# A change to a kernel

A Trainium2 kernel in raw Bass. Each change is traced through the code before it is run; then its result is given, and at the end why.

## The inputs

From the reference program:

~~~python
D_MODEL = 1024
BATCH = 1
SEQ = 256
DEPTH = 2
POOL_WINDOWS = (2, 4, 8, 16)
POOL_WIDTH = 512
POOL_GROUP = POOL_WIDTH // len(POOL_WINDOWS)
N_HEADS = 8
HEAD_DIM = 64
ATTN_WIDTH = N_HEADS * HEAD_DIM
MOBA_BLOCK = 256
MOBA_TOP_K = 3
Q_CHUNK = 64
ROPE_THETA = 10000.0
N_BRANCH = 2
IN_WIDTH = POOL_WIDTH + 3 * ATTN_WIDTH + N_BRANCH * D_MODEL
D_FF = 2816
EPS = 1e-6
NEG = -1e30
GDN_HEADS = 4
GDN_DK = 128
GDN_DV = 128
GDN_CONV = 4
GDN_CHUNK = 64
RET_HEADS = 4
RET_DK = 64
RET_DV = 128
RET_CHUNK = 64
DIL_HEADS = 4
DIL_DH = 128
DIL_PATTERNS = ((128, 1), (512, 4), (2048, 16))
DIFF_HEADS = 4
DIFF_DK = 64
DIFF_DV = 128
Q_BLOCK = 128
GDN_QK_W = GDN_HEADS * GDN_DK
GDN_V_W = GDN_HEADS * GDN_DV
GDN_CONV_W = 2 * GDN_QK_W + GDN_V_W
RET_QK_W = RET_HEADS * RET_DK
RET_V_W = RET_HEADS * RET_DV
IN0_SPLITS = (GDN_CONV_W, GDN_V_W, GDN_HEADS, GDN_HEADS, RET_QK_W, RET_QK_W, RET_V_W, RET_V_W)
IN0_W = sum(IN0_SPLITS)
MIX0_W = GDN_V_W + RET_V_W
def setup_inputs(seed=0):
    out = dict(first_inputs(seed))
    for name, value in second_inputs(seed + 1).items():
        if name != "x":
            out[name + "_2"] = value
    return out
def setup_inputs(seed=0):
    import zlib
    import numpy as np
    out = dict(_drawn_inputs(seed))
    spreads = {}
    factors = {'q_norm': 3.072,
     'k_norm': 2.902,
     'l0_ffn1_norm_2': 6.898,
     'l0_mix_norm_2': 3.474,
     'l0_gdn_norm_2': 8.0,
     'l0_ffn2_norm_2': 8.0,
     'l1_ffn1_norm_2': 8.0,
     'l1_mix_norm_2': 15.443,
     'l1_lambda_q1_2': 3.592,
     'l1_lambda_k1_2': 7.087,
     'l1_lambda_k2_2': 8.0,
     'l1_diff_norm_2': 200.0,
     'l1_ffn2_norm_2': 31.612,
     'final_norm_2': 24.286}
    for name, (base, spread) in spreads.items():
        noise = np.random.default_rng([zlib.crc32(name.encode()), seed]).standard_normal(out[name].shape)
        drawn = base * np.exp(spread * noise) if base else spread * noise
        out[name] = jnp.asarray(drawn.astype(out[name].dtype))
    for name, factor in factors.items():
        out[name] = (out[name] * factor).astype(out[name].dtype)
    return out
~~~

## The kernel

This version passes the check below. Parts that the changes do not touch are left out, as marked.

~~~python
from contextlib import ExitStack
import math
from concourse import mybir
F32 = mybir.dt.float32
F32R = mybir.dt.float32r
ALU = mybir.AluOpType
ACT = mybir.ActivationFunctionType
AX_X = mybir.AxisListType.X
P = 128
SEQ = 256
TT = SEQ // P
D = 1024
KT = D // P
DFF = 2816
LAMBDA_INIT = 0.8 - 0.6 * math.exp(-0.3)
DIL_SCALE = 128 ** -0.5
MIX_FLOATS = 21760
CH = 256
NCH = DFF // CH
EPS = 1e-6
NEG = -1e30
PIECE = 2048
SLOTS = 3
FIRST_ORDER = (0, 2, 1, 3)
# ... lines 25 to 29 left out
NORMED = {"ffn": 0, "pool_attn": 0, "delta_ret": 1, "dil_diff": 0}
# ... lines 31 to 35 left out
TURNS = {"ffn": 1, "pool_attn": 2, "delta_ret": 1, "dil_diff": 1}
PRODUCTS = {"ffn": 1, "pool_attn": 3, "delta_ret": 1, "dil_diff": 1}
# ... lines 38 to 44 left out
PIECES = {"ffn": 3 * NCH, "pool_attn": 24, "delta_ret": 18, "dil_diff": 16}
def build(nc, program, t):
    n_pieces = sum(PIECES[kind] for kind in program)
    first_piece = starts(program, PIECES)
    turn0 = starts(program, TURNS)
    out0 = starts(program, PRODUCTS)
# ... lines 51 to 59 left out
    with ExitStack() as ctx:
        def sb(name, shape, dt=F32):
            return ctx.enter_context(nc.sbuf_tensor(name, shape, dt))
        def sem(name):
            return ctx.enter_context(nc.semaphore(name))
        bank = [ctx.enter_context(nc.psum_tensor(f"bank{i}", [P, 512], F32)) for i in range(8)]
        w_raw = [sb(f"w_raw{s}", [P, PIECE]) for s in range(SLOTS)]
        w_hi = [sb(f"w_hi{s}", [P, PIECE], F32R) for s in range(SLOTS)]
        w_lo = [sb(f"w_lo{s}", [P, PIECE], F32R) for s in range(SLOTS)]
        x = sb("x", [P, TT, D])
        xn = sb("xn", [P, TT, D])
        gain = sb("gain", [P, (len(program) + 1) * KT])
        ident = sb("ident", [P, P])
        minus_half = sb("minus_half", [P, 16])
        stat = sb("stat", [P, 3, TT])
        xt_hi = sb("xt_hi", [P, KT, SEQ], F32R)
        xt_lo = sb("xt_lo", [P, KT, SEQ], F32R)
# ... lines 77 to 82 left out
        mix = sb("mix", [P, MIX_FLOATS])
        expsum = sb("expsum", [P, 2, TT, 8])
        negmax = sb("negmax", [P, 2, TT])
        hstat = sb("hstat", [P, 3, 16])
        def carve(sizes):
            parts, at = {}, 0
            for name, size in sizes.items():
                parts[name] = mix[:, at:at + size]
                at += size
            assert at <= MIX_FLOATS, at
            return parts
        landed = [sem(f"weights_landed{s}") for s in range(SLOTS)]
        hi_done = sem("hi_done")
        lo_done = sem("lo_done")
        used = sem("piece_used")
# ... lines 98 to 103 stand in the diff
        table_loaded = sem("act_table_loaded")
        cq_steps = sem("cq_rotation_steps")
        cq_ready = sem("cq_rotated")
        first_lo = sem("first_piece_lo")
        merged_ready = sem("branches_merged")
        id_in = sem("ident_in")
        gain_in = sem("gain_in")
        x_ready = sem("x_ready")
        ss_done = sem("squares_summed")
        xn_ready = sem("xn_ready")
        xt_done = sem("xt_transposed")
        xt_hi_done = sem("xt_hi_done")
        xt_lo_done = sem("xt_lo_done")
# ... lines 117 to 125 left out
        stored = sem("stored")
        params_in = sem("mixer_params_in")
# ... lines 128 to 167 left out
        mean_ready = sem("mean_square_ready")
        rstd_ready = sem("rstd_ready")
        half_ready = sem("minus_half_ready")
        block = ctx.enter_context(nc.Block())
        norms = len(program) + 1
        normed0 = starts(program, NORMED)
        late = [not NORMED[kind] for kind in program] + [False]
        def params_at(k):
            return 16 * sum(N_PARAMS[kind] for kind in program[:k + 1])
        def steps_of(p, first, shift):
            return [2 * (p - first) + tt + shift for tt in range(TT) if p >= first - 1 and 2 * (p - first) + tt + shift >= 0]
        def place(turn, j):
            return j if turn else FIRST_ORDER.index(j)
# ... lines 181 to 195 left out
        def psum3(b, k):
            return bank[b][:, :].rearrange("p (k q) -> p k q", k=k)
# ... lines 198 to 213 left out
        at_m = mats(xn[:, 0, :])
        qk_m = mats(xn[:, 1, :])
# ... lines 216 to 224 left out
        def _(sp):
            def load_x(j):
                tt, cols = j // 2, slice((j % 2) * 512, (j % 2 + 1) * 512)
                sp.dma_start(x[:, tt, cols], t["x"][tt * P:(tt + 1) * P, cols]).then_inc(x_in[j], 16)
            load_x(FIRST_ORDER[0])
            for q in range(4):
                sp.dma_start(w_raw[0][:, q * 512:(q + 1) * 512], t["weights"][0][:, q * 512:(q + 1) * 512]).then_inc(first_landed[q], 16)
            for j in FIRST_ORDER[1:]:
                load_x(j)
            for s in range(1, SLOTS):
                sp.dma_start(w_raw[s][:, :], t["weights"][s]).then_inc(landed[s], 16)
            rounds = n_pieces // SLOTS
            with sp.Fori(1, rounds) as i:
                for s in range(SLOTS):
                    sp.wait_ge(lo_done, i * SLOTS + (s + 1 - SLOTS))
                    sp.dma_start(w_raw[s][:, :], t["weights"][i * SLOTS + s]).then_inc(landed[s], 16)
            for m in range(rounds * SLOTS, n_pieces):
# ... lines 242 to 251 stand in the diff
                pool.wait_ge(mean_ready, TT * k + tt + 1)
                nc.gpsimd.tensor_tensor(stat[:, 2, tt:tt + 1], stat[:, 1, tt:tt + 1], minus_half[:, 0:1], ALU.pow).then_inc(rstd_ready, 1)
            pool.dma_start(gain[:, KT:], t["gains"][:, KT:]).then_inc(gain_in, 16)
            pool.memset(minus_half[:, :], -0.5).then_inc(half_ready, 1)
            pool.wait_ge(half_ready, 1)
            def head_rstd(i, n, at=0):
                pool.wait_ge(hmean_ready, i + 1)
                nc.gpsimd.tensor_tensor(hstat[:, 2, at:at + n], hstat[:, 1, at:at + n], minus_half[:, 0:n], ALU.pow).then_inc(hrstd_ready, 1)
            def load_pool_attn(i):
                for name in A_PARAMS:
                    src = t["a_" + name][i] if name in ("pool_w", "pool_scale", "qk_norm") else t["a_" + name]
                    pool.dma_start(A[name], src.to_broadcast([P, 128]) if name == "qk_norm" else src).then_inc(params_in, 16)
                for tt in range(TT):
                    pool.dma_start(tok(A["gates"])[:, tt, :], t["a_b_gate"][i].to_broadcast([P, 2048])).then_inc(params_in, 16)
            def rotate_cq(k):
# ... lines 267 to 275 left out
                nc.gpsimd.tensor_tensor(q, q, rot, ALU.add).then_inc(cq_ready, 1)
            def load_dil_diff():
                for name in B_PARAMS:
                    src = t["b_" + name]
                    pool.dma_start(B[name], src.to_broadcast([P, src.shape[1]]) if src.shape[0] == 1 else src).then_inc(params_in, 16)
            def load_delta_ret():
                for name in G_PARAMS:
                    src = t["g_" + name]
                    pool.dma_start(G[name], src.to_broadcast([P, src.shape[1]]) if src.shape[0] == 1 else src).then_inc(params_in, 16)
                for c in ct:
                    pool.dma_start(c[:, :, 0:3], t["g_zeros"].rearrange("p (c q) -> p c q", c=4)).then_inc(params_in, 16)
# ... lines 287 to 309 left out
            def load_params(k):
                kind = program[k] if k < len(program) else "ffn"
# ... lines 312 to 315 left out
                    load_dil_diff()
                    zero_other_head(B)
                if kind == "delta_ret":
                    load_delta_ret()
                if kind != "ffn":
# ... lines 321 to 334 stand in the diff
                    head_rstd(head_norm0[k] + 1, 16)
                if program[k] == "dil_diff":
                    rotate_cq(k)
                    for h in range(4):
                        head_rstd(head_norm0[k] + h, 2, 2 * h)
                if program[k] == "delta_ret":
                    delta_ret(k)
        @block.scalar
# ... lines 343 to 349 stand in the diff
                            hi_done if q == 3 else first_hi, 1)
                    return
                if m == 1:
                    act.wait_ge(landed[1], 16)
                    nc.scalar.activation(w_hi[1][:, 0:1024], w_raw[1][:, 0:1024], ACT.Copy).then_inc(second_hi, 1)
                    nc.scalar.activation(w_hi[1][:, 1024:2048], w_raw[1][:, 1024:2048], ACT.Copy).then_inc(hi_done, 1)
                    return
                act.wait_ge(landed[s], landed_count(m, s))
                if not first_in_slot:
                    act.wait_ge(used, m + (1 - SLOTS))
                nc.scalar.activation(w_hi[s][:, :], w_raw[s][:, :], ACT.Copy).then_inc(hi_done, 1)
            def landed_count(m, s):
                return 16 * (m // SLOTS + (1 if s else 0))
            def squares(k):
                for tt in range(TT):
                    if k == 0:
                        act.wait_ge(x_in[2 * tt], 16)
                        act.wait_ge(x_in[2 * tt + 1], 16)
                    else:
                        act.wait_ge(x_ready, 4 * (k - 1) + 2 * tt + 2)
                    nc.scalar.activation(xn[:, tt, :], x[:, tt, :], ACT.Square,
                                         accum_out=stat[:, 0, tt:tt + 1]).then_inc(ss_done, 1)
            def xt_high(turn, norm=None, halves=range(4)):
                for j in halves:
                    tt, g = j // 2, j % 2
                    act.wait_ge(xt_done, 4 * turn + place(turn, j) + 1)
                    toks = slice(tt * P, (tt + 1) * P)
                    if norm is None:
                        nc.scalar.activation(xt_hi[:, 4 * g:4 * g + 4, toks], psum3(4 + j, 4), ACT.Copy).then_inc(xt_hi_done, 1)
                        continue
                    for q in range(4):
# ... lines 381 to 386 stand in the diff
                def gates(c):
                    for tt in range(TT):
                        if tt == 0:
                            act.wait_ge(up_done, c + (NCH * f + 1))
                        else:
                            act.wait_ge(used, base + 2 if isinstance(c, int) and c == 0 else c * SLOTS + (base + 1))
                        b = bank[tt if isinstance(c, int) and c == 0 else 4 + tt]
                        nc.scalar.activation(gate[:, tt, :], b[:, 0:CH], ACT.Silu, scale=stat[:, 2, tt:tt + 1]).then_inc(gate_ready, 1)
                def ht_high(c):
# ... lines 396 to 398 left out
                    else:
                        act.wait_ge(hid_turned, c + (NCH - 2) * f)
                        act.wait_ge(used, c * SLOTS + (base + 2))
                    src = bank[6][:, :] if by_pe else hid_t
                    nc.scalar.activation(hidden_parts(c)[0], src.rearrange("p (k q) -> p k q", k=2),
                                         ACT.Copy).then_inc(ht_hi_done, 1)
# ... lines 405 to 411 left out
                def ahead(m, j, c):
# ... lines 413 to 419 left out
                    act.wait_ge(used, c * SLOTS + (base - 1 + j + 1 - SLOTS))
                    nc.scalar.activation(w_hi[s][:, :], w_raw[s][:, :], ACT.Copy).then_inc(hi_done, 1)
                split_hi(base + 2, (base + 2) % SLOTS, base + 2 < SLOTS)
                act.wait_ge(rstd_ready, TT * (k + 1))
# ... lines 424 to 435 left out
            def chunk_tile(k, j, tt, skipped):
                if tt == 0:
                    act.wait_ge(proj_done, chunk0[k] + j + 1 - skipped)
                else:
                    act.wait_ge(used, first_piece[k] + 2 * j + 2)
            def take(k, j, dst, func=ACT.Copy, skipped=0):
                if j == 0:
                    act.wait_ge(rstd_ready, TT * (k + 1))
                for tt in range(TT):
                    chunk_tile(k, j, tt, skipped)
                    nc.scalar.activation(dst[:, tt, :], bank[2 * (j % 2) + tt][:, :], func,
                                         scale=stat[:, 2, tt:tt + 1] if late[k] else 1.0).then_inc(act_evac, 1)
            def exp_map(g, i):
                act.wait_ge(max_ready, g + 1)
                pr = A["probs"][:, (g % 2) * 384:(g % 2) * 384 + 384]
                for tt, cols in enumerate((slice(0, P), slice(P, 3 * P))):
                    ins = nc.scalar.activation(pr[:, cols], pr[:, cols], ACT.Exp, bias=negmax[:, g % 2, tt:tt + 1],
                                               accum_out=expsum[:, 0, tt, i:i + 1])
                ins.then_inc(exp_done, 1)
            def take_probs(g):
# ... lines 456 to 458 left out
                nc.scalar.activation(A["probs_t"][:, (g % 2) * 384:(g % 2) * 384 + 384], bank[6][:, 0:384], ACT.Copy).then_inc(pt_ready, 1)
            def pair_high(src, dst):
                nc.scalar.activation(dst[0], psum3(src, 2), ACT.Copy).then_inc(bt_hi_done, 1)
            def bt_high(src, scale=None):
                for b in range(2):
                    for r in range(2):
                        ins = nc.scalar.activation(bt_hi[:, 2 * b + r, :], psum3(src + b, 2)[:, r, :], ACT.Copy,
                                                   scale=1.0 if scale is None else scale[:, 2 * b + r:2 * b + r + 1])
                ins.then_inc(bt_hi_done, 1)
            def pool_attn(k, i):
                n0, e0, g0 = first_piece[k], evac0[k], map0[k]
                u, q, kk, v = (tok(A[name]) for name in ("u", "q", "k", "v"))
                for p in range(PIECES["pool_attn"]):
# ... lines 472 to 474 left out
                    if p == 3:
                        take(k, 1, q)
                        act.wait_ge(act_evac, e0 + 4)
                        nc.scalar.activation(A["sq"], A["q"], ACT.Square).then_inc(hsq_done, 1)
# ... lines 479 to 482 left out
                    if p == 5:
# ... lines 484 to 486 left out
                        nc.scalar.activation(A["sq"], A["k"], ACT.Square).then_inc(hsq_done, 1)
                        act.wait_ge(params_in, params_at(k))
# ... lines 489 to 516 left out
            def delta_ret(k):
                n0 = first_piece[k]
                gates, e4 = G["gates"], G["e4"]
                def take_channels(i):
# ... lines 521 to 528 left out
                    for c in range(4):
                        ins = nc.scalar.activation(co[i % 2][:, c, :], psum3(b0 + c // 2, 2)[:, c % 2, :], ACT.Copy,
                                                   scale=G["conv"][:, (4 * i + c) * 4 + 3:(4 * i + c) * 4 + 4])
# ... lines 532 to 539 left out
                def square_heads(i):
# ... lines 541 to 543 left out
                    for n in range(8):
                        ins = nc.scalar.activation(G["rg"][:, n * P:(n + 1) * P], psum3(4 + n // 4, 4)[:, n % 4, :], ACT.Square,
                                                   accum_out=hstat[:, 0, n:n + 1])
# ... lines 547 to 557 left out
                def square_output(tt):
                    act.wait_ge(M["o_done"], 2 * tt + 2)
                    for h in range(4):
                        junk = G["rv"][:, (4 * tt + h) * P:(4 * tt + h + 1) * P]
                        ins = nc.scalar.activation(junk, psum3(6 + tt, 4)[:, h, :], ACT.Square,
                                                   accum_out=hstat[:, 0, 4 * tt + h:4 * tt + h + 1])
# ... lines 564 to 701 left out
            def turned_q_by_head(c, b0, bufs, phase):
                act.wait_ge(q_zeroed, phase)
                act.wait_ge(qkt_done, c + 1)
                for name, rows in (("qa", slice(0, 64)), ("qb", slice(64, P))):
                    for b in range(2):
                        ins = nc.scalar.activation(bufs[name][rows, b * 512:(b + 1) * 512], bank[b0 + b][rows, :], ACT.Copy)
                ins.then_inc(qkt_ready, 1)
            def turned_qk(c, name, b0, bufs=A):
                act.wait_ge(qkt_done, c + 1)
                for b in range(2):
                    ins = nc.scalar.activation(bufs[name][:, b * 512:(b + 1) * 512], bank[b0 + b][:, :], ACT.Copy)
# ... lines 713 to 715 left out
            for k, kind in enumerate(program):
                if k == 0:
                    act.dma_start(ident[:, :], t["ident"]).then_inc(id_in, 16)
                    act.dma_start(gain[:, 0:KT], t["gains"][:, 0:KT]).then_inc(first_gain_in, 16)
                    act.wait_ge(half_ready, 1)
                    nc.scalar.activation(hstat[:, 0, :], minus_half[:, :], ACT.Copy).then_inc(table_loaded, 1)
                    act.wait_ge(first_gain_in, 16)
                    xt_high(0, 0, FIRST_ORDER[:1])
                    split_hi(0, 0, True)
                    xt_high(0, 0, FIRST_ORDER[1:])
                    split_hi(1, 1, True)
                    squares(0)
                elif late[k]:
                    if k == 1:
                        act.wait_ge(gain_in, 16)
                    xt_high(turn0[k], k)
                    squares(k)
                else:
                    squares(k)
                    xt_high(turn0[k], k)
                if kind == "ffn":
                    ffn(f, k)
                    f += 1
                if kind == "pool_attn":
                    pool_attn(k, seen[kind])
                    seen[kind] += 1
                if kind == "dil_diff":
# ... lines 743 to 749 stand in the diff
            def link(ins):
                steps[0] += 1
                ins.then_inc(dve_step, 1)
# ... lines 753 to 761 stand in the diff
                if isinstance(m, int) and m == 1:
                    for h in range(2):
                        part = slice(h * 1024, (h + 1) * 1024)
                        dve.wait_ge(hi_done if h else second_hi, 2 if h else 1)
                        nc.vector.tensor_tensor(w_lo[1][:, part], w_raw[1][:, part], w_hi[1][:, part].bitcast(F32),
                                                ALU.subtract).then_inc(lo_done if h else second_lo, 1)
                    return
                dve.wait_ge(hi_done, m + 1)
                nc.vector.tensor_tensor(w_lo[s][:, :], w_raw[s][:, :], w_hi[s][:, :].bitcast(F32),
                                        ALU.subtract).then_inc(lo_done, 1)
            def mean_square(k, tt):
                dve.wait_ge(ss_done, TT * k + tt + 1)
                nc.vector.tensor_scalar(stat[:, 1, tt:tt + 1], stat[:, 0, tt:tt + 1], 1.0 / D, EPS, ALU.mult, ALU.add).then_inc(mean_ready, 1)
# ... lines 775 to 790 stand in the diff
                                                xt_hi[:, 4 * g:4 * g + 4, toks].bitcast(F32), ALU.subtract).then_inc(xt_lo_done, 1)
# ... lines 792 to 800 stand in the diff
                def hidden(c):
                    for tt in range(TT):
                        dve.wait_ge(gate_ready, c * TT + (TT * NCH * f + tt + 1))
                        b = bank[tt if isinstance(c, int) and c == 0 else 4 + tt]
                        nc.vector.scalar_tensor_tensor(out=hid[:, tt, :], in0=b[:, CH:2 * CH], scalar=stat[:, 2, tt:tt + 1],
                                                       in1=gate[:, tt, :], op0=ALU.mult, op1=ALU.mult).then_inc(hid_ready, 1)
# ... lines 807 to 814 left out
                def ht_low(c):
# ... lines 816 to 818 left out
                    nc.vector.tensor_tensor(hidden_parts(c)[1], src.rearrange("p (k q) -> p k q", k=2),
                                            hidden_parts(c)[0].bitcast(F32), ALU.subtract).then_inc(ht_lo_done, 1)
# ... lines 821 to 833 left out
                dve.wait_ge(rstd_ready, TT * (k + 1))
# ... lines 835 to 841 left out
            def half_done(o, j, last_piece):
                if j < 3:
                    dve.wait_ge(out_done, 3 * o + j + 1)
                else:
                    dve.wait_ge(used, last_piece + 1)
            def add_to_x(k, o, scale, split):
                for j in range(4):
                    half_done(o, j, first_piece[k] + PIECES[program[k]] - 1)
                    xs = x[:, j // 2, (j % 2) * 512:(j % 2 + 1) * 512]
                    nc.vector.scalar_tensor_tensor(out=xs, in0=bank[j][:, :], scalar=scale, in1=xs,
                                                   op0=ALU.mult, op1=ALU.add).then_inc(x_ready, 1)
                    if j == 0 and not late[k + 1] and split < n_pieces:
                        split_lo(split, split % SLOTS)
                    if late[k + 1] and j:
                        xt_low(turn0[k + 1], k + 1, (j - 1,))
                    if not late[k + 1] and j == 2:
                        mean_square(k + 1, 0)
                if late[k + 1]:
                    if split < n_pieces:
                        split_lo(split, split % SLOTS)
                    xt_low(turn0[k + 1], k + 1, (3,))
                    for tt in range(TT):
                        mean_square(k + 1, tt)
                else:
# ... lines 866 to 871 stand in the diff
            def delta_ret(k):
                n0, e0, h0 = first_piece[k], evac0[k], head_norm0[k]
                gates = G["gates"]
                per_head = lambda v: v.rearrange("p (n w) -> p n w", w=P)
                th = lambda v: v.unsqueeze(2).broadcast_to([P, 8, P])
# ... lines 877 to 881 left out
                def mean_of_heads(i, scale, eps):
                    dve.wait_ge(hsq_done, h0 + i + 1)
                    nc.vector.tensor_scalar(hstat[:, 1, 0:8], hstat[:, 0, 0:8], scale, eps, ALU.mult, ALU.add).then_inc(hmean_ready, 1)
                def convolve(i, beside_last=None):
                    dve.wait_ge(M["ct_ready"], i + 1)
                    for j in range(3):
                        for c in range(4):
                            w = (4 * i + c) * 4 + j
                            ins = nc.vector.scalar_tensor_tensor(out=co[i % 2][:, c, :], in0=ct[i % 2][:, c, j:j + SEQ],
                                                                 scalar=conv[:, w:w + 1], in1=co[i % 2][:, c, :],
                                                                 op0=ALU.mult, op1=ALU.add)
                        if j < 2:
                            link(ins)
# ... lines 895 to 899 left out
                def update(l):
                    for tt in range(TT):
                        dve.wait_ge(M["y_done"], TT * (l - 1) + tt + 1)
                        if l < 5:
                            a = inv[:, tt].rearrange("p h q -> p (h q)")
                            nc.vector.tensor_tensor(a, a, bank[6 + tt][:, :], ALU.subtract)
                        a = inv_t[:, tt].rearrange("p h q -> p (h q)")
                        nc.vector.tensor_tensor(a, a, bank[4 + tt][:, :], ALU.subtract).then_inc(M["x_updated"], 1)
# ... lines 908 to 914 left out
                def new_values(n):
                    tt, rows = n // 2, slice(64 * (n % 2), 64 * (n % 2) + 64)
                    dve.wait_ge(M["vw_done"], n)
                    nc.vector.tensor_tensor(v_new[rows].rearrange("p h e -> p (h e)"), tok(G["q_qd_u"])[rows, tt, :],
                                            bank[4][rows, :], ALU.subtract).then_inc(M["vn_ready"], 1)
# ... lines 920 to 929 left out
                def output_mean(tt):
                    dve.wait_ge(hsq_done, h0 + 4 + tt)
                    cols = slice(4 * tt, 4 * tt + 4)
                    nc.vector.tensor_scalar(hstat[:, 1, cols], hstat[:, 0, cols], 1.0 / P, EPS, ALU.mult, ALU.add).then_inc(hmean_ready, 1)
# ... lines 934 to 944 left out
                nc.vector.tensor_tensor(ba_lo[:, :], G["ba"], ba_hi[:, :].bitcast(F32), ALU.subtract).then_inc(M["ba_split"], 1)
# ... lines 946 to 948 left out
                for p in range(PIECES["delta_ret"]):
# ... lines 950 to 955 left out
                    if p == 7:
# ... lines 957 to 966 left out
                        nc.vector.tensor_tensor(flat(inv_t), each(ident[:, :]), flat(inv_t), ALU.subtract).then_inc(M["xt0_ready"], 1)
# ... lines 968 to 1156 left out
            def soft(g, scale, mask):
# ... lines 1158 to 1161 left out
                nc.vector.scalar_tensor_tensor(out=pr, in0=bank[4 + g % 2][:, 0:384], scalar=scale, in1=mask,
                                               op0=ALU.mult, op1=ALU.add).then_inc(s_masked, 1)
# ... lines 1164 to 1173 left out
            def pair_low(c, src, dst):
                dve.wait_ge(bt_hi_done, c + 1)
                nc.vector.tensor_tensor(dst[1], psum3(src, 2), dst[0].bitcast(F32), ALU.subtract).then_inc(bt_lo_done, 1)
# ... lines 1177 to 1187 left out
            def pool_attn(k, i):
# ... lines 1189 to 1198 left out
                for p in range(last + 1):
                    if p not in (19, last):
                        ahead(n0 + p)
                    if p == 0:
                        rope_gains(k)
                        dve.wait_ge(rstd_ready, TT * (k + 1))
# ... lines 1205 to 1224 left out
                    if p in (9, 11, 13, 15):
                        j = (p - 1) // 2
                        for tt in range(TT):
                            if tt == 0:
                                dve.wait_ge(proj_done, chunk0[k] + j + 1)
                            else:
                                dve.wait_ge(used, n0 + 2 * j + 2)
                            gs = gates[:, tt, (j - 4) * 512:(j - 3) * 512]
                            nc.vector.scalar_tensor_tensor(out=gs, in0=bank[2 * (j % 2) + tt][:, :], scalar=stat[:, 2, tt:tt + 1],
                                                           in1=gs, op0=ALU.mult, op1=ALU.add).then_inc(gate_added, 1)
                    if p == 17:
                        dve.wait_ge(gates_ready, 2 * i + 1)
                        for j in range(4):
                            tt, cols = j // 2, slice((j % 2) * 512, (j % 2 + 1) * 512)
                            half_done(o0, j, n0 + 17)
                            nc.vector.tensor_tensor(xn[:, tt, cols], bank[j][:, :], gates[:, tt, cols], ALU.mult).then_inc(branch_ready, 1)
                    if p == 19:
                        dve.wait_ge(gates_ready, 2 * i + 2)
                        for j in range(4):
                            tt, cols = j // 2, slice((j % 2) * 512, (j % 2 + 1) * 512)
                            half_done(o0 + 1, j, n0 + 19)
                            g1 = gates[:, tt, D + (j % 2) * 512:D + (j % 2 + 1) * 512]
                            link(nc.vector.tensor_tensor(g1, bank[j][:, :], g1, ALU.mult))
                            nc.vector.tensor_tensor(xn[:, tt, cols], xn[:, tt, cols], g1, ALU.add).then_inc(merged_ready, 1)
                            if j:
                                xt_low(turn0[k] + 1, None, (j - 1,))
                        xt_low(turn0[k] + 1, None, (3,))
                        ahead(n0 + p)
                add_to_x(k, o0 + 2, 1.0, n0 + last + 2)
            seen = {"pool_attn": 0}
# ... lines 1255 to 1260 stand in the diff
                    xt_low(0, 0, FIRST_ORDER[1:])
                    split_lo(1, 1)
                    dve.wait_ge(gain_in, 16)
                    for tt in range(TT):
                        mean_square(0, tt)
                elif not late[k]:
                    xt_low(turn0[k], k)
# ... lines 1268 to 1274 stand in the diff
                if kind == "dil_diff":
                    dil_diff(k)
                if kind == "delta_ret":
                    delta_ret(k)
        @block.tensor
        def _(pe):
            def three(out, a_hi, a_lo, b_hi, b_lo, start, stop):
                nc.tensor.matmul(out, a_hi, b_hi, start=start, stop=False)
                nc.tensor.matmul(out, a_hi, b_lo, start=False, stop=False)
                return nc.tensor.matmul(out, a_lo, b_hi, start=False, stop=stop)
            def turn(src, j):
                tt, g = j // 2, j % 2
                for q in range(4):
                    c = (4 * g + q) * P
                    ins = nc.tensor.transpose(bank[4 + j][:, q * P:(q + 1) * P], src[:, tt, c:c + P], ident[:, :])
                ins.then_inc(xt_done, 1)
            def turn_x(k, halves):
                for j in halves:
                    if not late[k]:
                        pe.wait_ge(xn_ready, TT * normed0[k] + j // 2 + 1)
                    elif k:
                        pe.wait_ge(x_ready, 4 * (k - 1) + j + 1)
                    else:
                        pe.wait_ge(x_in[j], 16)
                    turn(x if late[k] else xn, j)
            def turn_early(k, j):
                if late[k] and j in (1, 2):
                    turn_x(k, (j - 1,))
            def turn_first(k):
                if k == 0:
                    turn_x(k, FIRST_ORDER[:1])
# ... lines 1306 to 1314 stand in the diff
                def up(c, hook=None):
                    for half in range(2):
                        s = (base + half + (0 if isinstance(c, int) and c == 0 else 2)) % SLOTS
                        m = (base + half) if isinstance(c, int) and c == 0 else c * SLOTS + (base + 2 - SLOTS + half)
                        opening = isinstance(c, int) and c == 0
                        if not isinstance(m, int) or m > 1:
                            pe.wait_ge(lo_done, m + 1)
                        for tt in range(TT):
# ... lines 1323 to 1339 stand in the diff
                            if tt == 1:
                                ins.then_inc(used, 1)
                        if half == 0 and hook:
                            hook()
                def down(c, m, s, hook=None):
# ... lines 1345 to 1348 left out
                    for tt in range(TT):
                        a = slice(tt * P, (tt + 1) * P)
                        for h in range(2):
                            for q in range(2):
                                ins = three(bank[2 * tt + h][:, :], hidden_parts(c)[0][:, q, a], hidden_parts(c)[1][:, q, a],
                                            down_view(w_hi[s], q, h), down_view(w_lo[s], q, h),
# ... lines 1355 to 1358 left out
                            if j == 3:
                                ins.then_inc(used, 1)
# ... lines 1361 to 1364 left out
                def turn_hidden(c):
                    pe.wait_ge(hid_ready, c * TT + (TT * NCH * f + TT))
                    for q in range(2):
                        for tt in range(TT):
                            ins = nc.tensor.transpose(bank[6][:, q * SEQ + tt * P:q * SEQ + (tt + 1) * P],
                                                      hid[:, tt, q * P:(q + 1) * P], ident[:, :])
# ... lines 1371 to 1383 left out
            def chunk_piece(k, n, j, half, hook=None):
                s = n % SLOTS
                pe.wait_ge(lo_done, n + 1)
                for tt in range(TT):
                    if j == 0:
                        pe.wait_ge(xt_lo_done, 4 * turn0[k] + 2 * tt + half + 1)
# ... lines 1390 to 1396 left out
                    if tt == TT - 1:
                        ins.then_inc(used, 1)
# ... lines 1399 to 1402 left out
            def product(n, pieces, operand, before=None, ready=None, after=None, between=None):
                for i in range(pieces):
                    s = (n + i) % SLOTS
                    pe.wait_ge(lo_done, n + i + 1)
                    for tt in range(TT):
# ... lines 1408 to 1412 left out
                        for h in range(2):
# ... lines 1414 to 1419 left out
                            if j == 3:
                                ins.then_inc(used, 1)
# ... lines 1422 to 1555 left out
            def delta_ret(k):
# ... lines 1557 to 1568 left out
                def channels_piece(i, half):
# ... lines 1570 to 1575 left out
                    for c in range(4):
                        out = psum3(b0 + c // 2, 2)[:, c % 2, :]
                        for q in range(4):
                            kt_ = 4 * half + q
                            cols = slice(q * 512 + c * P, q * 512 + (c + 1) * P)
# ... lines 1581 to 1618 left out
                def level_b(l):
                    for tt in range(TT):
                        pe.wait_ge(M["t1_ready"], TT * (l - 1) + tt + 1)
                        for h in range(4):
                            cols = slice(h * P, (h + 1) * P)
# ... lines 1624 to 1634 left out
                def read_out(n, what):
                    tt, lo = n // 2, 64 * (n % 2)
                    rows = slice(lo, lo + 64)
                    toks = slice(tt * P + lo, tt * P + lo + 64)
# ... lines 1639 to 1646 left out
                def old_values(n):
                    tt, lo = n // 2, 64 * (n % 2)
                    toks = slice(tt * P + lo, tt * P + lo + 64)
# ... lines 1650 to 1678 left out
                def hook(p, tt):
# ... lines 1680 to 1726 left out
                    if p >= 10 and tt == 1:
# ... lines 1728 to 1734 left out
                        if p == 12:
                            pe.wait_ge(act_evac, e0 + 4)
                            for h in range(4):
                                pr, cols = retention_probs(h), slice(h * P, (h + 1) * P)
# ... lines 1739 to 1894 left out
def ffn_pieces(w_up, w_down):
    import numpy as np
    ups = []
    for c in range(NCH):
        cols = np.r_[c * CH:(c + 1) * CH, DFF + c * CH:DFF + (c + 1) * CH]
# ... lines 1900 to 1911 left out
def rope_table(width):
    import numpy as np
    half = width // 2
# ... lines 1915 to 2002 left out
~~~

## The check

Each version is built for the chip and then run in the instruction-level simulator with its race detector on. The run must end, and the outputs must be finite and agree with the reference within bounds. A version can fail by a data race, a semaphore race, a deadlock, NaN or inf, wrong values, a read of memory that it has not written, or a refusal by the build. The simulator fills memory that was never written with NaN and refuses most reads of bytes that still belong to an earlier tile. The race detector takes semaphore waits and drains, with what follows from them, as order. Queue order serves between TensorE's matmuls and transposes, except in the row-tile case below; on another engine it does not order a compute instruction's write after an earlier compute instruction's read, whatever the distance. It also counts as data races, when nothing orders them, two engines on one PSUM bank and 32-partition quadrant, reads included; two matmuls from different row tiles of one tiling mode into one bank and quadrant; and two Pool instructions in which different Q7 cores both read or both write the same 16 partitions, the cores being counted from each operand's start partition. A wait on an engine's compute instruction covers its earlier compute instructions. Most reads of SBUF or PSUM bytes last written under another tensor's name are refused, padding included.

## Change 1, to the kernel above

~~~diff
--- before.py
+++ after.py
@@ -98,6 +98,11 @@
         x_in = [sem(f"x_quarter_in{j}") for j in range(4)]
         first_landed = [sem(f"first_piece_landed{q}") for q in range(4)]
         first_hi = sem("first_piece_hi")
+        first_xt_hi = sem("first_turned_hi")
+        first_xt_lo = sem("first_turned_lo")
+        final_ready = [sem(f"out_half_ready{j}") for j in range(4)]
+        final_rstd = sem("final_rstd_ready")
+        final_gained = sem("final_gain_applied")
         second_hi = sem("second_piece_half_hi")
         second_lo = sem("second_piece_half_lo")
         first_gain_in = sem("first_gain_in")
@@ -242,10 +247,11 @@
                 s = m % SLOTS
                 sp.wait_ge(lo_done, m + 1 - SLOTS)
                 sp.dma_start(w_raw[s][:, :], t["weights"][m]).then_inc(landed[s], 16)
-            for tt in range(TT):
-                sp.wait_ge(xn_ready, TT * normed0[-1] + tt + 1)
-                sp.dma_start(t["out"][tt * P:(tt + 1) * P, :], xn[:, tt, :]).then_inc(stored, 16)
-            sp.wait_ge(stored, 16 * TT)
+            for i, j in enumerate((0, 1, 3)):
+                tt, cols = j // 2, slice((j % 2) * 512, (j % 2 + 1) * 512)
+                sp.wait_ge(final_ready[j], 1)
+                sp.dma_start(t["out"][tt * P:(tt + 1) * P, cols], xn[:, tt, cols]).then_inc(stored, 16)
+            sp.wait_ge(stored, 16 * 4)
         @block.gpsimd
         def _(pool):
             def rstd(k, tt):
@@ -321,14 +327,15 @@
                     seen[kind] += 1
             load_params(0)
             for k in range(norms):
+                if k == len(program):
+                    break
                 for tt in range(TT):
                     rstd(k, tt)
-                if k == len(program):
-                    break
                 if k == len(program) - 1:
                     pool.wait_ge(params_in, params_at(k))
                     pool.dma_start(mix[:, 0:D], t["final_gain"].to_broadcast([P, D])).then_inc(params_in, 16)
                 if program[k] == "ffn":
+                    pool.wait_ge(used, first_piece[k] + 9)
                     load_params(k + 1)
                 if program[k] == "pool_attn":
                     head_rstd(head_norm0[k], 16)
@@ -343,7 +350,7 @@
         def _(act):
             def split_hi(m, s, first_in_slot=False):
                 if m == 0:
-                    for q in range(4):
+                    for q in range(1, 4):
                         part = slice(q * 512, (q + 1) * 512)
                         act.wait_ge(first_landed[q], 16)
                         nc.scalar.activation(w_hi[0][:, part], w_raw[0][:, part], ACT.Copy).then_inc(
@@ -381,6 +388,8 @@
                         c = norm * KT + 4 * g + q
                         ins = nc.scalar.activation(xt_hi[:, 4 * g + q, toks], psum3(4 + j, 4)[:, q, :], ACT.Copy,
                                                    scale=gain[:, c:c + 1])
+                        if turn == 0 and j == 0 and q < 3:
+                            ins.then_inc(first_xt_hi, 1)
                     ins.then_inc(xt_hi_done, 1)
             def ffn(f, k):
                 base = first_piece[k]
@@ -743,7 +752,23 @@
                     dil_diff(k)
                 if kind == "delta_ret":
                     delta_ret(k)
-            squares(norms - 1)
+            def square_half(j):
+                act.wait_ge(x_ready, 4 * (norms - 2) + j + 1)
+                nc.scalar.activation(mix[:, 4096 + j * 512:4608 + j * 512], x[:, j // 2, (j % 2) * 512:(j % 2 + 1) * 512], ACT.Square,
+                                     accum_out=hstat[:, 0, j:j + 1]).then_inc(ss_done, 1)
+            def scale_half(j):
+                tt, cols = j // 2, slice((j % 2) * 512, (j % 2 + 1) * 512)
+                act.wait_ge(final_gained, j + 1)
+                act.wait_ge(final_rstd, tt + 1)
+                nc.scalar.activation(xn[:, tt, cols], xn[:, tt, cols], ACT.Copy, scale=stat[:, 2, tt:tt + 1]).then_inc(final_ready[j], 1)
+            square_half(0)
+            square_half(1)
+            square_half(2)
+            scale_half(0)
+            square_half(3)
+            scale_half(2)
+            act.wait_ge(final_ready[2], 1)
+            act.dma_start(t["out"][P:2 * P, 0:512], xn[:, 1, 0:512]).then_inc(stored, 16)
         @block.vector
         def _(dve):
             steps = [0]
@@ -753,9 +778,9 @@
                 dve.wait_ge(dve_step, steps[0])
             def split_lo(m, s):
                 if isinstance(m, int) and m == 0:
-                    for q in range(4):
+                    for q in range(1, 4):
                         part = slice(q * 512, (q + 1) * 512)
-                        dve.wait_ge(hi_done if q == 3 else first_hi, 1 if q == 3 else q + 1)
+                        dve.wait_ge(hi_done if q == 3 else first_hi, 1 if q == 3 else q)
                         nc.vector.tensor_tensor(w_lo[0][:, part], w_raw[0][:, part], w_hi[0][:, part].bitcast(F32),
                                                 ALU.subtract).then_inc(lo_done if q == 3 else first_lo, 1)
                     return
@@ -775,16 +800,13 @@
             def norm(k, tt):
                 dve.wait_ge(rstd_ready, TT * k + tt + 1)
                 rstd = stat[:, 2, tt:tt + 1]
-                if k == norms - 1:
-                    dve.wait_ge(params_in, params_at(len(program)) + 16)
-                    nc.vector.scalar_tensor_tensor(out=xn[:, tt, :], in0=x[:, tt, :], scalar=rstd, in1=mix[:, 0:D],
-                                                   op0=ALU.mult, op1=ALU.mult).then_inc(xn_ready, 1)
-                else:
-                    nc.vector.tensor_scalar(xn[:, tt, :], x[:, tt, :], rstd, None, ALU.mult).then_inc(xn_ready, 1)
+                nc.vector.tensor_scalar(xn[:, tt, :], x[:, tt, :], rstd, None, ALU.mult).then_inc(xn_ready, 1)
             def xt_low(turn, norm=None, halves=range(4)):
                 for j in halves:
                     tt, g = j // 2, j % 2
-                    dve.wait_ge(xt_hi_done, 4 * turn + place(turn, j) + 1)
+                    opening = turn == 0 and j == 0
+                    if not opening:
+                        dve.wait_ge(xt_hi_done, 4 * turn + place(turn, j) + 1)
                     toks = slice(tt * P, (tt + 1) * P)
                     if norm is None:
                         nc.vector.tensor_tensor(xt_lo[:, 4 * g:4 * g + 4, toks], psum3(4 + j, 4),
@@ -792,9 +814,13 @@
                         continue
                     for q in range(4):
                         c = norm * KT + 4 * g + q
+                        if opening:
+                            dve.wait_ge(first_xt_hi if q < 3 else xt_hi_done, q + 1 if q < 3 else 1)
                         ins = nc.vector.scalar_tensor_tensor(out=xt_lo[:, 4 * g + q, toks], in0=psum3(4 + j, 4)[:, q, :],
                                                              scalar=gain[:, c:c + 1], in1=xt_hi[:, 4 * g + q, toks].bitcast(F32),
                                                              op0=ALU.mult, op1=ALU.subtract)
+                        if opening and q < 3:
+                            ins.then_inc(first_xt_lo, 1)
                     ins.then_inc(xt_lo_done, 1)
             def ffn(f, k):
                 base = first_piece[k]
@@ -866,6 +892,41 @@
                     norm(k + 1, 0)
                     mean_square(k + 1, 1)
                     norm(k + 1, 1)
+            def finish(k, o):
+                def add_half(j):
+                    half_done(o, j, first_piece[k] + PIECES[program[k]] - 1)
+                    xs = x[:, j // 2, (j % 2) * 512:(j % 2 + 1) * 512]
+                    nc.vector.scalar_tensor_tensor(out=xs, in0=bank[j][:, :], scalar=0.5, in1=xs,
+                                                   op0=ALU.mult, op1=ALU.add).then_inc(x_ready, 1)
+                def gain_half(j):
+                    tt, cols = j // 2, slice((j % 2) * 512, (j % 2 + 1) * 512)
+                    dve.wait_ge(x_ready, 4 * k + j + 1)
+                    nc.vector.scalar_tensor_tensor(out=xn[:, tt, cols], in0=x[:, tt, cols], scalar=float(D) ** 0.5, in1=mix[:, cols],
+                                                   op0=ALU.mult, op1=ALU.mult).then_inc(final_gained, 1)
+                def final_scale(tt):
+                    dve.wait_ge(ss_done, TT * (k + 1) + 2 * tt + 1)
+                    link(nc.vector.tensor_scalar(hstat[:, 1, tt:tt + 1], hstat[:, 0, 2 * tt:2 * tt + 1], D * EPS, None, ALU.add))
+                    dve.wait_ge(ss_done, TT * (k + 1) + 2 * tt + 2)
+                    nc.vector.tensor_scalar(stat[:, 2, tt:tt + 1], hstat[:, 0, 2 * tt + 1:2 * tt + 2], hstat[:, 1, tt:tt + 1], -0.5,
+                                            ALU.add, ALU.mult).then_inc(final_rstd, 1)
+                def scale_half(j):
+                    tt, cols = j // 2, slice((j % 2) * 512, (j % 2 + 1) * 512)
+                    dve.wait_ge(final_rstd, tt + 1)
+                    dve.wait_ge(final_gained, j + 1)
+                    nc.vector.tensor_scalar(xn[:, tt, cols], xn[:, tt, cols], stat[:, 2, tt:tt + 1], None, ALU.mult).then_inc(final_ready[j], 1)
+                dve.wait_ge(params_in, params_at(len(program)) + 16)
+                add_half(0)
+                gain_half(0)
+                add_half(1)
+                gain_half(1)
+                add_half(2)
+                final_scale(0)
+                gain_half(2)
+                add_half(3)
+                gain_half(3)
+                scale_half(1)
+                final_scale(1)
+                scale_half(3)
             def ahead(m):
                 if m + 2 < n_pieces:
                     split_lo(m + 2, (m + 2) % SLOTS)
@@ -1255,6 +1316,10 @@
             f = 0
             for k, kind in enumerate(program):
                 if k == 0:
+                    dve.wait_ge(first_landed[0], 16)
+                    link(nc.vector.tensor_copy(w_hi[0][:, 0:512], w_raw[0][:, 0:512]))
+                    nc.vector.tensor_tensor(w_lo[0][:, 0:512], w_raw[0][:, 0:512], w_hi[0][:, 0:512].bitcast(F32),
+                                            ALU.subtract).then_inc(first_lo, 1)
                     dve.wait_ge(first_gain_in, 16)
                     xt_low(0, 0, FIRST_ORDER[:1])
                     split_lo(0, 0)
@@ -1268,7 +1333,10 @@
                 if kind == "ffn":
                     ffn(f, k)
                     f += 1
-                    add_to_x(k, out0[k], 0.5, first_piece[k] + 34)
+                    if k == len(program) - 1:
+                        finish(k, out0[k])
+                    else:
+                        add_to_x(k, out0[k], 0.5, first_piece[k] + 34)
                 if kind == "pool_attn":
                     pool_attn(k, seen[kind])
                     seen[kind] += 1
@@ -1306,9 +1374,7 @@
                 else:
                     turn_x(k, (2,) if late[k] else range(4))
             def turn_rest(k):
-                if k == 0:
-                    turn_x(k, FIRST_ORDER[1:])
-                elif late[k]:
+                if late[k]:
                     turn_x(k, (3,))
             def ffn(f, k, n0):
                 base = n0
@@ -1323,17 +1389,23 @@
                             if half == 0 and not (isinstance(c, int) and c <= 1):
                                 pe.wait_ge(hid_ready, c * TT + (TT * NCH * f + tt + 1 - TT))
                             if isinstance(c, int) and c == 0:
-                                pe.wait_ge(xt_lo_done, 4 * turn0[k] + place(turn0[k], 2 * tt + half) + 1)
+                                if k or tt or half:
+                                    pe.wait_ge(xt_lo_done, 4 * turn0[k] + place(turn0[k], 2 * tt + half) + 1)
                             for q in range(4):
                                 if isinstance(m, int) and m == 0 and tt == 0:
                                     pe.wait_ge(lo_done if q == 3 else first_lo, 1 if q == 3 else q + 1)
+                                    pe.wait_ge(xt_lo_done if q == 3 else first_xt_lo, 1 if q == 3 else q + 1)
                                 if isinstance(m, int) and m == 1 and tt == 0 and q % 2 == 0:
                                     pe.wait_ge(lo_done if q else second_lo, 2 if q else 1)
                                 kt = 4 * half + q
                                 a = slice(tt * P, (tt + 1) * P)
                                 ins = three(bank[tt if opening else 4 + tt][:, :], xt_hi[:, kt, a], xt_lo[:, kt, a],
                                             up_view(w_hi[s], q), up_view(w_lo[s], q), kt == 0, kt == KT - 1)
-                                if opening and half == 0 and tt == 0 and q == (3 if k else 1):
+                                if k == 0 and opening and half == 0 and (tt, q) == (0, 2):
+                                    turn_x(k, FIRST_ORDER[1:2])
+                                if k == 0 and opening and half == 0 and (tt, q) == (1, 1):
+                                    turn_x(k, FIRST_ORDER[2:])
+                                if k and opening and half == 0 and (tt, q) == (0, 3):
                                     turn_rest(k)
                             if half == 1 and tt == 0:
                                 ins.then_inc(up_done, 1)
~~~

### Trace

1. The hunks, in order.
 - Semaphores: adds first_xt_hi, first_xt_lo, final_ready[0..3], final_rstd, final_gained.
 - SP: the tail stores halves 0, 1 and 3 of xn, then waits stored for 64.
 - Pool: no rstd for the last norm, and a wait on used before load_params in ffn.
 - ACT split_hi: piece 0 starts at q=1.
 - ACT xt_high: first_xt_hi increments while reading bank 4.
 - ACT tail: square_half writes mix[4096:6144] and hstat[:,0,0:4]; scale_half writes xn; one DMA store.
 - DVE split_lo: starts at q=1, with shifted counts.
 - DVE norm and xt_low: the final branch goes; the opening reads bank 4 per q.
 - DVE finish: new, using x, xn, hstat, stat and mix.
 - DVE start: w_hi[0][:,0:512] and its low part.
 - DVE ffn: calls finish for the last block.
 - PE turn_rest and up: transposes into banks 6, 5, 7 are moved; waits per q.

2. Stores. SP issues 3 DMAs and ACT issues 1, each adding 16 to stored: 64, which equals `16 * 4`. SP waits final_ready[0], [1], [3]; ACT waits final_ready[2]. ACT's scale_half sets 0 and 2, DVE's sets 1 and 3, one increment each. A wait for the full total leaves no ambiguity about which DMA landed.

3. Pool. The final rstd goes, and finish calls no mean_square, so neither side waits on the other. For k = len(program)-1, both rstd calls still precede the final gain load. Could `pool.wait_ge(used, first_piece[k] + 9)` block? The ffn has 33 pieces, and both its rstd values were produced before this wait. PE can pass the ninth piece without parameters of block k+1 in any printed line. It closes.

4. First weight piece. DVE waits first_landed[0], copies 512 columns into w_hi[0] through link, which waits dve_step, then writes w_lo and sets first_lo to 1. ACT q=1,2 set first_hi to 1,2, and q=3 sets hi_done to 1. DVE split_lo waits first_hi for 1,2 and hi_done for 1. It raises first_lo to 2,3 and then lo_done to 1. PE waits first_lo 1,2,3 and lo_done 1. The counts agree. SP refills w_raw[0] after lo_done 1, which covers the earlier DVE reads.

5. PE order at k=0. Half 0, tt 0 runs q=0,1,2; `turn_x(k, FIRST_ORDER[1:2])` then transposes j=2 into bank 6. Tile tt=1 waits xt_lo_done for place(2)+1 = 2, and j=2 is already issued. After (1,1), j=1 and j=3 go into banks 5 and 7. Half 1 waits for 3, then 4. The accumulation is in banks 0 and 1, so the transposes do not touch the open groups. There is no cycle here.

6. The opening turn, element by element. PE writes bank 4 with four transposes, then xt_done. ACT reads `psum3(4 + j, 4)[:, q, :]` for q=0..3 with j=0, that is bank 4 columns 0:128, 128:256, 256:384, 384:512. The new line `if turn == 0 and j == 0 and q < 3: ins.then_inc(first_xt_hi, 1)` publishes each read singly, and the fourth sets xt_hi_done.
 DVE's opening first executes `dve.wait_ge(first_xt_hi if q < 3 else xt_hi_done, q + 1 if q < 3 else 1)`, and then reads `in0=psum3(4 + j, 4)[:, q, :]`.
 Is the subtraction's own data ready? For q=0 the wait is first_xt_hi >= 1, after ACT wrote xt_hi[:,0,0:128]. Yes.
 Is the whole bank free of ACT? At first_xt_hi = 1, ACT has completed only q=0. Its q=1 instruction is next in its queue and has no wait on DVE. DVE q=0 reads bank 4, partitions 0-127, while ACT q=1 may read bank 4, partitions 0-127.
 The columns differ, but the bank and all four quadrants are shared. The Trainium skill's page on PSUM (Partial Sum Buffer) says that a collision goes by bank and quadrant, ScalarE read against VectorE read at disjoint columns included. The check counts reads as well.

7. Could another edge order the pair? ACT q=1 would need a wait that follows DVE q=0, such as one on first_xt_lo, and ACT's opening loop has none. DVE q=0 would need a wait that covers ACT q=1, such as the one on xt_hi_done, and `if not opening:` now skips that wait. DVE q=1 against ACT q=2, and q=2 against ACT q=3, have the same form. Only DVE q=3 follows all of ACT's reads. The removed wait was exactly the one that kept ACT out of bank 4 before DVE entered. For j=2, 1, 3 the old wait remains. The pair is unordered on every schedule.

8. finish, counts. With k = len-1, ss_done stands at TT*(k+1) before the tail. Halves 0,1 raise it by 1,2 and halves 2,3 by 3,4; final_scale(tt) waits +2*tt+1 and +2*tt+2. x_ready reaches 4*k+j+1 per half, matching ACT's 4*(norms-2)+j+1. final_gained counts 1..4 in the order 0,1,2,3. The link in final_scale covers hstat[:,1]. The square scratch starts at float 4096 and the gain lies in 0:1024, so they are disjoint. Overwriting stat[:,2] follows ACT's gates through ss_done, and DVE's hidden reads through hid_ready, PE and out_done.

9. finish, values. The gain half forms x * 32 * gain, as float(1024)**0.5 = 32. The root mean square form then needs (sum + D*EPS) ** -0.5. The printed line is `hstat[:, 1, tt:tt + 1], -0.5, ALU.add, ALU.mult`. For a sum of 1024 it gives (1024 + 0.001) * -0.5, about -512, where 1/32 is needed. The output would be negated and about 16384 times too large. No later line takes a power, and both scale_half functions only multiply by stat[:,2]. This is a second fault: finite, wrong values, visible only when outputs are compared.

10. Weighing. The semaphore counts, the refills and the store total close, and no cycle appears. Two faults stand. The bank 4 overlap of ACT and DVE comes in the first turn and is certain by the stated detector rule. The factor -0.5 used as a multiplier is certain too, but is met only at the final comparison. The forecast is that the race detector reports bank 4 first; should it let reads of disjoint columns through, wrong values would follow.

Verdict before the run: it fails with a data race (chance of passing: 2 in 100).

### Result

The version failed with a data race.

~~~text
PsumBankConflict: PSUM bank conflict (core 0): DVE READ(bank4) and the earlier Activation READ(bank4) both use PSUM bank 4, partitions 0-31, and nothing orders them: the earlier instruction is Activation instruction #7 and engine DVE is only synchronized with Activation instructions through #4.
Prior Instruction I-267 : ACT Activation out=[dt.float32r@xt_hi_set+768:[[2048, 128], [1, 128]]] in=[dt.float32@bank4_set+384:[[512, 128], [1, 128]], 0, dt.float32@gain_set+3:[[104, 128], [1, 1]], 0] func=ActivationFunctionType.Copy  update:S[xt_hi_done]++1
Current Instruction I-2097 : DVE TensorScalarPtr wait:S[first_turned_hi]>=1 out=[dt.float32r@xt_lo_set:[[2048, 128], [1, 128]]] in=[dt.float32@bank4_set:[[512, 128], [1, 128]], dt.float32@gain_set:[[104, 128], [1, 1]], dt.float32@xt_hi_set:[[2048, 128], [1, 128]]] op0=AluOpType.mult reverse0=False op1=AluOpType.subtract reverse1=False apply_transpose=False is_tensor_scalar_addr=False is_scalar_tensor_tensor=True is_tensor_tensor_scan=False negate_second_output=False  update:S[first_turned_lo]++1
~~~

## Trying a fix

Steps 6 and 7 found it: the message's DVE instruction I-2097 waits only for `first_turned_hi` 1, while I-267, Activation instruction #7, is the fourth read of bank4, at offset 384. DVE knows Activation only through #4. Step 9's `ALU.mult` in `final_scale` is a second fault and is mended too.

~~~diff
--- before.py
+++ after.py
@@ -99,5 +99,4 @@
         first_landed = [sem(f"first_piece_landed{q}") for q in range(4)]
         first_hi = sem("first_piece_hi")
-        first_xt_hi = sem("first_turned_hi")
         first_xt_lo = sem("first_turned_lo")
         final_ready = [sem(f"out_half_ready{j}") for j in range(4)]
@@ -389,6 +388,4 @@
                         ins = nc.scalar.activation(xt_hi[:, 4 * g + q, toks], psum3(4 + j, 4)[:, q, :], ACT.Copy,
                                                    scale=gain[:, c:c + 1])
-                        if turn == 0 and j == 0 and q < 3:
-                            ins.then_inc(first_xt_hi, 1)
                     ins.then_inc(xt_hi_done, 1)
             def ffn(f, k):
@@ -806,6 +803,5 @@
                     tt, g = j // 2, j % 2
                     opening = turn == 0 and j == 0
-                    if not opening:
-                        dve.wait_ge(xt_hi_done, 4 * turn + place(turn, j) + 1)
+                    dve.wait_ge(xt_hi_done, 4 * turn + place(turn, j) + 1)
                     toks = slice(tt * P, (tt + 1) * P)
                     if norm is None:
@@ -815,6 +811,4 @@
                     for q in range(4):
                         c = norm * KT + 4 * g + q
-                        if opening:
-                            dve.wait_ge(first_xt_hi if q < 3 else xt_hi_done, q + 1 if q < 3 else 1)
                         ins = nc.vector.scalar_tensor_tensor(out=xt_lo[:, 4 * g + q, toks], in0=psum3(4 + j, 4)[:, q, :],
                                                              scalar=gain[:, c:c + 1], in1=xt_hi[:, 4 * g + q, toks].bitcast(F32),
@@ -909,5 +903,5 @@
                     dve.wait_ge(ss_done, TT * (k + 1) + 2 * tt + 2)
                     nc.vector.tensor_scalar(stat[:, 2, tt:tt + 1], hstat[:, 0, 2 * tt + 1:2 * tt + 2], hstat[:, 1, tt:tt + 1], -0.5,
-                                            ALU.add, ALU.mult).then_inc(final_rstd, 1)
+                                            ALU.add, ALU.pow).then_inc(final_rstd, 1)
                 def scale_half(j):
                     tt, cols = j // 2, slice((j % 2) * 512, (j % 2 + 1) * 512)
~~~

For j=0 `place` gives 0, so DVE waits for `xt_hi_done` 1, after all four ACT reads of bank 4. The `first_xt_lo` increments remain, so PE's counts 1, 2, 3 still close. `ALU.pow` turns a sum of 1024 into about 1/32, matching the factor 32. The main risk is that `pow` is printed only on Pool with `tensor_tensor`; the build may refuse the DVE form. An unseen user of mix could also conflict with the square scratch. Chance of passing: 77 in 100.

The patched version was refused by the build.

~~~text
DOES NOT COMPILE: (TensorScalarPtr: I-4185)Source Kernel "kernel:"File "kernel.py",line 904 [INTERNAL_ERROR] [NCC_IXCG864] ISA check failed
 6# 0x000055EAAA0ED59B in bin/walrus_driver
[cut]
~~~

### A second try, on top of the first

The first cause is not refuted: this run stopped in the build, before any race check. The first patch fell short in `final_scale`. Counting from the hunk that begins at line 892, less the six lines the patch removed, line 904 is the `tensor_scalar` into `stat[:, 2, tt:tt + 1]` whose second operation became `ALU.pow`. The ISA check refuses that TensorScalarPtr. The message does not name the offending field and is cut; the power on DVE is the likely one, as it is what the patch altered there. A repair must supply the power in a form that builds. The only one printed is Pool's `tensor_tensor` with `minus_half`, in `rstd`. DVE should leave the sum in `stat[:, 1]` and raise `mean_ready`; Pool should raise `final_rstd`, which both `scale_half` functions already await.

~~~diff
--- before.py
+++ after.py
@@ -256,5 +256,6 @@
             def rstd(k, tt):
                 pool.wait_ge(mean_ready, TT * k + tt + 1)
-                nc.gpsimd.tensor_tensor(stat[:, 2, tt:tt + 1], stat[:, 1, tt:tt + 1], minus_half[:, 0:1], ALU.pow).then_inc(rstd_ready, 1)
+                nc.gpsimd.tensor_tensor(stat[:, 2, tt:tt + 1], stat[:, 1, tt:tt + 1], minus_half[:, 0:1], ALU.pow).then_inc(
+                    final_rstd if k == norms - 1 else rstd_ready, 1)
             pool.dma_start(gain[:, KT:], t["gains"][:, KT:]).then_inc(gain_in, 16)
             pool.memset(minus_half[:, :], -0.5).then_inc(half_ready, 1)
@@ -327,8 +328,8 @@
             load_params(0)
             for k in range(norms):
+                for tt in range(TT):
+                    rstd(k, tt)
                 if k == len(program):
                     break
-                for tt in range(TT):
-                    rstd(k, tt)
                 if k == len(program) - 1:
                     pool.wait_ge(params_in, params_at(k))
@@ -902,6 +903,6 @@
                     link(nc.vector.tensor_scalar(hstat[:, 1, tt:tt + 1], hstat[:, 0, 2 * tt:2 * tt + 1], D * EPS, None, ALU.add))
                     dve.wait_ge(ss_done, TT * (k + 1) + 2 * tt + 2)
-                    nc.vector.tensor_scalar(stat[:, 2, tt:tt + 1], hstat[:, 0, 2 * tt + 1:2 * tt + 2], hstat[:, 1, tt:tt + 1], -0.5,
-                                            ALU.add, ALU.pow).then_inc(final_rstd, 1)
+                    nc.vector.tensor_scalar(stat[:, 1, tt:tt + 1], hstat[:, 0, 2 * tt + 1:2 * tt + 2], hstat[:, 1, tt:tt + 1], None,
+                                            ALU.add).then_inc(mean_ready, 1)
                 def scale_half(j):
                     tt, cols = j // 2, slice((j % 2) * 512, (j % 2 + 1) * 512)
~~~

The earlier norms leave `mean_ready` at `TT * len(program)`, so Pool's last two waits take DVE's two new increments and raise `final_rstd` to 1 and 2. Pool's write of `stat[:, 2]` follows DVE's reads through `mean_ready` and ACT's through `ss_done`. The sum of 1024 gives about 1/32 as required. Neither engine waits in a circle. What remains is the unseen use of mix, and the opening turn, which no run has yet tested. Chance of passing: 86 in 100.

The patched version passed the check.

The pass confirms the order on bank 4 and the power on Pool together; neither hunk was tested alone, and the patched version was not run on a chip. The patch cures both faults. It gives up the overlap of DVE with ACT's four opening reads and the final scale on DVE alone. The second cause calls Pool's power "The only one printed", "in `rstd`"; `head_rstd` prints the same form.

## Why change 1 failed

The deciding rule is the checker's: two engines on one bank and 32-partition quadrant must be ordered, reads included, and separate columns do not help. Before the change, the full xt_hi_done wait kept DVE out until ACT's q=3 ended.

The second fault falls under a rule of values: the scale must be (sum + D*EPS) to the power -0.5, and a multiplication by -0.5 is not that power. The build took the DVE instruction with `ALU.mult` and refused it with `ALU.pow`, so here the power has to come from another form. Before the change, Pool's `rstd` took the power -0.5 for the last norm too, of the mean square plus EPS.

A chip would be exposed to the bank overlap too: the Trainium skill's PSUM page measured ScalarE-read with VectorE-read collisions, with error status 1004 and mostly wrong data. This kernel on a chip: not run.

The trace in hindsight. The forecast was right. Steps 6 and 7 decided it. They paired DVE q=0 with ACT q=1; the message prints the later ACT q=3, in the same unordered window.

Step 9's second fault was not reached by the first run, and no run shows its wrong values. Its arithmetic holds: about 1024 × -0.5 = -512 against 1/32, a factor of -16384. The patched version does not have it: DVE leaves the sum in `stat[:, 1]`, raises mean_ready, and Pool's `rstd` takes the power. A power written on DVE, the direct reading of step 9, was refused by the build.

The first stop left step 8's counts and step 5's claim of no cycle open. The pass bears out both for the patched version, in which Pool stands between mean_ready and final_rstd.

To carry over. When a change replaces a wait for an engine's last access to a PSUM bank with waits on per-slice increments, check whether that engine still reads or writes the bank, in the same 32-partition quadrants, once the second engine is let in. Accesses by two engines collide by bank and quadrant, not by column, reads against reads included.
